# A change to a kernel

A Trainium2 kernel in Tile. Each change is traced through the code before it is run; then its result is given, and at the end why.

## The inputs

From the reference program:

~~~python
D_MODEL = 2048
BATCH = 1
SEQ = 256
DEPTH = 2
CHUNK = 64
Q_BLOCK = 128
N_MIXERS = 2
N_ATTN_LAYERS = (DEPTH + 1) // 2
N_GDN_LAYERS = DEPTH // 2
RMS_EPS = 1e-6
DIFF_HEADS = D_MODEL // 256
DIFF_HEAD_DIM = 128
DIFF_QK_DIM = 2 * DIFF_HEADS * DIFF_HEAD_DIM
DIFF_V_DIM = DIFF_HEADS * 2 * DIFF_HEAD_DIM
LAMBDA_STD = 0.1
GDN_HEAD_DIM = 128
GDN_QK_HEADS = D_MODEL // 128
GDN_V_HEADS = 2 * GDN_QK_HEADS
GDN_REPEAT = GDN_V_HEADS // GDN_QK_HEADS
GDN_KEY_DIM = GDN_QK_HEADS * GDN_HEAD_DIM
GDN_VALUE_DIM = GDN_V_HEADS * GDN_HEAD_DIM
GDN_CONV = 4
GDN_IN_DIM = 2 * GDN_KEY_DIM + 2 * GDN_VALUE_DIM + 2 * GDN_V_HEADS
D_FF = ((8 * D_MODEL // 3 + 127) // 128) * 128
FFN_CONV = 3
kernel_name = 'hybrid_diffattn_gdn_convffn'
_drawn_inputs = setup_inputs
def setup_inputs(seed: int = 0) -> dict:
    key = jax.random.key(seed)
    ks = jax.random.split(key, 24)
    f32 = jnp.float32
    def nrm(k, shape, scale):
        return jax.random.normal(k, shape, dtype=f32) * scale
    def gain(k, shape):
        return 1.0 + 0.02 * jax.random.normal(k, shape, dtype=f32)
    na, nb = N_ATTN_LAYERS, N_GDN_LAYERS
    dt = jnp.exp(jax.random.uniform(ks[16], (nb, GDN_V_HEADS), dtype=f32,
                                    minval=math.log(0.001), maxval=math.log(0.1)))
    return {
        'x': nrm(ks[0], (BATCH, SEQ, D_MODEL), 1.0),
        'mixer_norm': gain(ks[1], (DEPTH, D_MODEL)),
        'ffn_norm': gain(ks[2], (DEPTH, D_MODEL)),
        'diff_w_qkv': nrm(ks[3], (na, D_MODEL, 2 * DIFF_QK_DIM + DIFF_V_DIM), D_MODEL ** -0.5),
        'diff_q_norm': gain(ks[4], (na, DIFF_HEAD_DIM)),
        'diff_k_norm': gain(ks[5], (na, DIFF_HEAD_DIM)),
        'diff_lambda_q1': nrm(ks[6], (na, DIFF_HEAD_DIM), LAMBDA_STD),
        'diff_lambda_k1': nrm(ks[7], (na, DIFF_HEAD_DIM), LAMBDA_STD),
        'diff_lambda_q2': nrm(ks[8], (na, DIFF_HEAD_DIM), LAMBDA_STD),
        'diff_lambda_k2': nrm(ks[9], (na, DIFF_HEAD_DIM), LAMBDA_STD),
        'diff_subln': gain(ks[10], (na, 2 * DIFF_HEAD_DIM)),
        'diff_w_o': nrm(ks[11], (na, DIFF_V_DIM, D_MODEL), DIFF_V_DIM ** -0.5),
        'gdn_w_in': nrm(ks[12], (nb, D_MODEL, GDN_IN_DIM), D_MODEL ** -0.5),
        'gdn_conv_w': nrm(ks[13], (nb, GDN_CONV, 2 * GDN_KEY_DIM + GDN_VALUE_DIM), GDN_CONV ** -0.5),
        'gdn_A_log': jnp.log(jax.random.uniform(ks[14], (nb, GDN_V_HEADS), dtype=f32, minval=1.0, maxval=16.0)),
        'gdn_dt_bias': dt + jnp.log(-jnp.expm1(-dt)),
        'gdn_norm': gain(ks[15], (nb, GDN_HEAD_DIM)),
        'gdn_w_out': nrm(ks[17], (nb, GDN_VALUE_DIM, D_MODEL), GDN_VALUE_DIM ** -0.5),
        'ffn_w_up': nrm(ks[18], (DEPTH, D_MODEL, 2 * D_FF), D_MODEL ** -0.5),
        'ffn_conv_w': nrm(ks[19], (DEPTH, FFN_CONV, 2 * D_FF), FFN_CONV ** -0.5),
        'ffn_conv_b': nrm(ks[20], (DEPTH, 2 * D_FF), 0.02),
        'ffn_w_down': nrm(ks[21], (DEPTH, D_FF, D_MODEL), D_FF ** -0.5),
    }
def setup_inputs(seed=0):
    import zlib
    import numpy as np
    out = dict(_drawn_inputs(seed))
    spreads = {}
    factors = {'ffn_norm': 3.095,
     'diff_q_norm': 3.875,
     'diff_k_norm': 3.379,
     'diff_subln': 3.268,
     'gdn_norm': 6.932,
     'ffn_conv_b': 3.174}
    for name, (base, spread) in spreads.items():
        noise = np.random.default_rng([zlib.crc32(name.encode()), seed]).standard_normal(out[name].shape)
        drawn = base * np.exp(spread * noise) if base else spread * noise
        out[name] = __import__('jax').numpy.asarray(drawn.astype(out[name].dtype))
    for name, factor in factors.items():
        out[name] = (out[name] * factor).astype(out[name].dtype)
    return out
~~~

## The kernel

This version passes the check below. Parts that the changes do not touch are left out, as marked.

~~~python
import math
from collections import deque
from contextlib import ExitStack
import concourse.bass as bass
import concourse.tile as tile
from concourse import mybir
F32 = mybir.dt.float32
F32R = mybir.dt.float32r
AF = mybir.ActivationFunctionType
ALU = mybir.AluOpType
AX = mybir.AxisListType
PSUM = bass.MemoryType.PSUM
DATA = mybir.DependencyInfo(mybir.DependencyClass.Sync, mybir.DependencyReason.DATA)
P = 128
T = 256
D = 2048
KD = D // P
EPS = 1e-6
CK = 4
LNEXP = "natural_log_exp_and_others"
class Trunk:
    def __init__(self, ctx, tc):
        self.tc, self.nc = tc, tc.nc
        nc = self.nc
        self.bg = deque()
        self.cp = ctx.enter_context(tc.tile_pool(name="cp", bufs=1))
        self.wp = ctx.enter_context(tc.tile_pool(name="wp", bufs=2))
        self.sp = ctx.enter_context(tc.tile_pool(name="sp", bufs=2))
        self.dps = ctx.enter_context(tc.tile_pool(name="dps", bufs=2, space=PSUM))
        self.dr = ctx.enter_context(tc.tile_pool(name="dr", bufs=1, space=bass.MemoryType.DRAM))
        self.mps = ctx.enter_context(tc.tile_pool(name="mps", bufs=4, space=PSUM))
        self.ones = self.cp.tile([P, P], F32, tag="ones", name="ones")
        nc.vector.memset(self.ones, 1.0)
        self.eps = self.cp.tile([P, 1], F32, tag="eps", name="eps")
        nc.vector.memset(self.eps, EPS)
        self.x = self.cp.tile([P, KD, T], F32, tag="x", name="x")
        self.hs = self.cp.tile([P, KD * 2 * T], F32R, tag="h", name="h")
        self.h = self.rows(self.hs, KD)
        self.onesr = self.cp.tile([P, P], F32R, tag="onesr", name="onesr")
        nc.vector.tensor_copy(self.onesr, self.ones)
        self.squares = []
        self.ss = None
        nc.scalar.preload_act_table_set(LNEXP)
    def rows(self, t, n):
        return [t[:, k * 2 * T:(k + 1) * 2 * T].rearrange("p (i t) -> p i t", i=2) for k in range(n)]
    def mp(self):
        return self.mps.tile([P, 512], F32, tag="mp", name="mp")
    def spawn(self, gen):
        self.bg.append(gen)
    def tick(self):
        for g in list(self.bg):
            if next(g, self) is self:
                self.bg.remove(g)
    def weights(self, ap):
        nc = self.nc
        nk, n = ap.shape[1:]
        def tile_(tag, dt, bufs):
            t = self.wp.tile([P, CK * T], dt, tag=tag, name=tag, bufs=bufs)
            return t[:, :nk * n].rearrange("p (k n) -> p k n", n=n)
        raw, hi, lo = tile_("raw", F32, 3), tile_("whi", F32R, 4), tile_("wlo", F32R, 4)
        nc.sync.dma_start(raw, ap)
        nc.scalar.copy(hi, raw)
        nc.vector.tensor_tensor(lo, raw, hi.bitcast(F32), ALU.subtract)
        return hi, lo
    def chunks(self, kt, ck, first=0):
        c = [(k, min(ck, kt - k)) for k in range(0, kt, ck)]
        return [(0, first), (first, c[0][1] - first)] + c[1:] if first else c
    def banks(self):
        return self.dps.tile([P, 2, 2 * T], F32, tag="ps", name="ps")
    def dense(self, w, kt, acts, tiles=2, lead=0, wide=True):
        nc = self.nc
        ps = self.banks()
        n = 2 * T if wide else T
        for k0, nk in self.chunks(kt, CK, lead):
            hi, lo = self.weights(w[:, k0:k0 + nk, :])
            steps = [(k, c) for k in range(nk) for c in range(tiles)]
            if k0 + nk == kt:
                steps = [(k, c) for c in range(tiles) for k in range(nk)]
            for k, c in steps:
                a = acts(k0 + k)
                first, last = k0 + k == 0, k0 + k == kt - 1
                s = slice(c * P, (c + 1) * P)
                nc.tensor.matmul(ps[:, c, :n], hi[:, k, s], self.turns(a[:, :n // T, :]), start=first, stop=False)
                nc.tensor.matmul(ps[:, c, :T], lo[:, k, s], self.turns(a[:, :1, :]), start=False, stop=last and wide)
                if not wide:
                    nc.tensor.matmul(ps[:, c, :T], hi[:, k, s], self.turns(a[:, 1:, :]), start=False, stop=last)
            self.tick()
        return ps
    def turns(self, a):
        return a.rearrange("p i (q j) -> p i j q", q=2)
    def halves(self, ps):
        return [ps[:, :, i * T:(i + 1) * T].rearrange("p c (j q) -> p c q j", q=2) for i in range(2)]
    def merge(self, ps, u, pool=None):
        nc = self.nc
        n = u.shape[1]
        main, small = self.halves(ps[:, :n])
        v = "p c (q j) -> p c q j"
        if pool is None:
            r = self.rstd.rearrange("p (q j) -> p q j", q=2).unsqueeze(1).to_broadcast([P, n, 2, P])
            nc.vector.tensor_tensor(u.rearrange(v, q=2), main, r, ALU.mult)
            return
        t = pool.tile([P, 2, T], F32, tag="mt", name="mt", bufs=2)[:, :n]
        nc.scalar.copy(t.rearrange(v, q=2), small)
        nc.vector.tensor_tensor(u.rearrange(v, q=2), main, t.rearrange(v, q=2), ALU.add)
        nc.vector.tensor_tensor(u, u, self.rstd.unsqueeze(1).to_broadcast([P, n, T]), ALU.mult)
    def dense_tok(self, w, kt, acts):
        nc = self.nc
        ps = self.banks()
        for k0, nk in self.chunks(kt, CK // 2):
            hi, lo = self.weights(w[:, k0:k0 + nk, :])
            for k in range(nk):
                a = acts(k0 + k)
                first, last = k0 + k == 0, k0 + k == kt - 1
                for c in range(2):
                    ah, al = (a[:, i, c * P:(c + 1) * P] for i in range(2))
                    wh, wl = self.turns(hi[:, k:k + 1, :]), self.turns(lo[:, k:k + 1, :])
                    nc.tensor.matmul(ps[:, c, :], ah, wh, start=first, stop=False)
                    nc.tensor.matmul(ps[:, c, :], ah, wl, start=False, stop=False)
                    nc.tensor.matmul(ps[:, c, :], al, wh, start=False, stop=last)
            self.tick()
        return ps
    def h_acts(self, k):
        return self.h[k]
    def norm_tile(self, k, gcol):
        nc = self.nc
        xt = self.x[:, k, :]
        hi, lo = self.h[k][:, 0, :], self.h[k][:, 1, :]
        nc.scalar.mul(hi, xt, gcol)
        nc.vector.scalar_tensor_tensor(lo, xt, gcol, hi.bitcast(F32), ALU.mult, ALU.subtract)
        self.squares.append(k)
    def add_squares(self):
        nc = self.nc
        for k in self.squares:
            if self.ss is None:
                self.ss = self.sp.tile([P, T], F32, tag="ss", name="ss", bufs=1)
                nc.scalar.square(self.ss, self.x[:, k, :])
                continue
            sq = self.sp.tile([P, T], F32, tag="sq", name="sq", bufs=2)
            nc.scalar.square(sq, self.x[:, k, :])
            nc.vector.tensor_tensor(self.ss, self.ss, sq, ALU.add)
        self.squares = []
    def norm_stat(self, wait=1):
        nc = self.nc
        r = self.sp.tile([P, T + 2], F32, tag="rstd", name="rstd", bufs=1)
        self.rstd, self.rstdc = r[:, :T], r[:, T:]
        for _ in range(wait):
            yield
        self.add_squares()
        yield
        self.add_squares()
        ss, self.ss = self.ss, None
        ps = self.mp()
        nc.tensor.matmul(ps[:, :T], self.ones, ss, start=True, stop=True)
        for c in range(2):
            nc.tensor.matmul(ps[:, T + c:T + c + 1], ss[:, c * P:(c + 1) * P], self.ones[:, :1], start=True, stop=True)
        m = self.sp.tile([P, T + 2], F32, tag="sq", name="ms", bufs=2)
        nc.vector.tensor_scalar(m, ps[:, :T + 2], 1.0 / D, EPS, ALU.mult, ALU.add)
        nc.scalar.activation(r, m, AF.Ln)
        nc.scalar.activation(r, r, AF.Exp, scale=-0.5)
        nc.vector.tensor_tensor(m, m, r, ALU.mult)
        nc.vector.tensor_tensor(m, m, r, ALU.mult)
        nc.vector.tensor_scalar(m, m, -0.5, 1.5, ALU.mult, ALU.add)
        nc.vector.tensor_tensor(r, r, m, ALU.mult)
    def lnexp(self, inst):
        p = self.nc.scalar.preload_act_table_set(LNEXP)
        self.tc.add_manual_dep(p.ins, inst.ins.name, DATA)
        return self.tc.issue_after(p.ins)
    def conv(self, out, u, taps, bias):
        nc = self.nc
        n = len(taps)
        if bias is None:
            nc.scalar.mul(out, u, taps[n - 1])
        else:
            nc.scalar.activation(out, u, AF.Identity, bias=bias, scale=taps[n - 1])
        for j in range(1, n):
            nc.vector.scalar_tensor_tensor(
                out[:, j:], u[:, :T - j], taps[n - 1 - j], out[:, j:], ALU.mult, ALU.add)
    def rsqrt(self, out, ps, n):
        nc = self.nc
        nc.scalar.activation(out, ps, AF.Ln, bias=self.eps, scale=1.0 / n)
        nc.scalar.activation(out, out, AF.Exp, scale=-0.5)
    def split(self, out, a):
        self.nc.scalar.copy(out[:, 0], a)
        self.nc.vector.tensor_tensor(out[:, 1], a, out[:, 0].bitcast(F32), ALU.subtract)
    def total(self, out, parts):
        n = len(parts)
        for i, p in enumerate(parts):
            for j in range(2):
                last = self.nc.tensor.matmul(out, self.onesr, self.pairs(p[:, j]), start=i + j == 0, stop=i + j == n)
        return last
    def pairs(self, a):
        return a.rearrange("p c t -> p t c") if len(a.shape) == 3 else a.rearrange("p (c t) -> p t c", c=2)
    def apart(self, ps):
        return ps.rearrange("p (t c) -> p c t", c=2)
    def add_x(self, k, n, ps, wide=True):
        x = self.x[:, k:k + n, :].rearrange("p c (q j) -> p c q j", q=2)
        for part in self.halves(ps)[:1 + wide]:
            self.nc.vector.tensor_tensor(x, part, x, ALU.add)
    def add_out(self, blk, ps, done, wide=True):
        self.add_x(2 * blk, 2, ps, wide)
        if done:
            for c in range(2):
                done(2 * blk + c)
            self.add_squares()
    def project(self, w, kt, acts, done, final=False):
        n = KD // 2
        for b in range(n):
            ps = self.dense(w[b], kt, acts)
            if b < n - final:
                self.add_out(b, ps, done)
                continue
            for c in range(2):
                k = 2 * b + c
                self.add_x(k, 1, ps[:, c:c + 1])
                done(k)
    def ffn(self, w_up, w_down, nj, cols_ap, done, final=False):
        nc = self.nc
        self.spawn(self.norm_stat())
        with self.tc.tile_pool(name="fp", bufs=1) as fp:
            cols = fp.tile([P, 8 * nj + 64], F32, tag="fcols", name="fcols")[:, :8 * nj]
# ... lines 221 to 223 left out
            rows = self.rows(fp.tile([P, nj * 2 * T], F32R, tag="ac", name="ac"), nj)
            for j in range(nj):
                ps = self.dense(w_up[j], KD, self.h_acts)
                c = []
                u = fp.tile([P, 2, T], F32, tag="u", name="u", bufs=2)
                self.merge(ps, u, fp)
                for half in range(2):
                    o = fp.tile([P, T], F32, tag=f"cv{half}", name="cv", bufs=2)
                    c4 = [cols[:, t, half, j:j + 1] for t in range(4)]
                    self.conv(o, u[:, half, :], c4[:3], c4[3])
                    c.append(o)
                nc.scalar.activation(c[1], c[1], AF.Silu)
                a = c[0]
                nc.vector.tensor_tensor(a, c[0], c[1], ALU.mult)
                ac = rows[j]
                self.split(ac, a)
                acts.append(ac)
            self.project(w_down, nj, lambda k: acts[k], done, final)
    def attention(self, w_qk, w_v, w_o, nh, dist_ap, ident_ap, qg, kg, lvec, sub, start, done, lambda_init):
        nc, mp = self.nc, self.mp
        with self.tc.tile_pool(name="at", bufs=1) as at:
            self.spawn(self.norm_stat(3))
            qgs = at.tile([P, 1], F32, tag="qgs", name="qgs")
            subs = at.tile([P, 2], F32, tag="subs", name="subs")
            lp = at.tile([P, 2], F32, tag="lp", name="lp")
            nlam = at.tile([P, 1], F32, tag="nlam", name="nlam")
            dist = at.tile([P, 384], F32, tag="dist", name="dist")
            ident = at.tile([P, P], F32, tag="ident", name="ident")
            rng = [slice(0, P), slice(P, 384)]
            def prepare():
                for _ in range(5):
                    yield
                nc.sync.dma_start(dist, dist_ap)
                nc.sync.dma_start(ident, ident_ap)
                nc.vector.tensor_scalar(qgs, qg, P ** -0.5, None, ALU.mult)
                nc.vector.tensor_scalar(subs, sub, 1.0 - lambda_init, None, ALU.mult)
                for i in range(2):
                    nc.vector.tensor_tensor(
                        lp[:, i:i + 1], lvec[:, 2 * i:2 * i + 1], lvec[:, 2 * i + 1:2 * i + 2], ALU.mult)
                yield
                pl = mp()
                nc.tensor.matmul(pl[:, :2], self.ones, lp, start=True, stop=True)
                nc.scalar.activation(lp, pl[:, :2], AF.Exp)
                nc.vector.tensor_scalar(nlam, lp[:, 1:2], lp[:, 0:1], -lambda_init, ALU.subtract, ALU.add)
            self.spawn(prepare())
            def squares(r):
                sq = at.tile([P, 2, T], F32, tag="sq", name="sq", bufs=2)
                nc.scalar.square(sq, r)
                sp = at.tile([P, 2, 2, T], F32R, tag="sqp", name="sqp", bufs=3)
                self.split(sp, sq)
                return sp
            def normed(ps, gain):
                r = at.tile([P, 2, T], F32, tag="qkr", name="qkr", bufs=3)
                self.merge(ps, r, at)
                sq = squares(r)
                qn = at.tile([P, 2, T], F32, tag="qkn", name="qkn", bufs=4)
                def go():
                    yield
                    pn = mp()
                    self.total(pn, [sq])
                    ri = at.tile([P, 2, T], F32, tag="ri", name="ri", bufs=2)
                    self.rsqrt(ri, self.apart(pn), P)
                    nc.vector.scalar_tensor_tensor(qn, r, gain, ri, ALU.mult, ALU.mult)
                return qn, go()
            def weigh(h, qn, kn, go, aT):
                yield from go
                yield
                slope = 2.0 ** (-8.0 * (h + 1) / nh)
                l = at.tile([P, 2, 2], F32, tag="l", name="l", bufs=2)
                pr = []
                for s in range(2):
                    sc = mp()
                    nc.tensor.matmul(sc[:, rng[0]], qn[:, s, :P], kn[:, s, :P], start=True, stop=True)
                    nc.tensor.matmul(sc[:, rng[1]], qn[:, s, P:], kn[:, s, :], start=True, stop=True)
                    t = at.tile([P, 384], F32, tag="sc", name="sc", bufs=4)
                    nc.vector.scalar_tensor_tensor(t, dist, -slope, sc[:, :384], ALU.mult, ALU.add)
                    nm = at.tile([P, 2], F32, tag="nm", name="nm", bufs=4)
                    for c in range(2):
                        nc.vector.tensor_reduce(nm[:, c:c + 1], t[:, rng[c]], AX.X, ALU.max, negate=True)
                        nc.scalar.activation(t[:, rng[c]], t[:, rng[c]], AF.Exp, bias=nm[:, c:c + 1],
                                             accum_out=l[:, s, c:c + 1])
                    pr.append(t)
                nc.vector.reciprocal(l, l)
                nc.vector.tensor_scalar(l[:, 1, :], l[:, 1, :], nlam, None, ALU.mult)
                for c in range(2):
                    a, b = pr[0][:, rng[c]], pr[1][:, rng[c]]
                    nc.vector.tensor_scalar(a, a, l[:, 0, c:c + 1], None, ALU.mult)
                    nc.vector.scalar_tensor_tensor(a, b, l[:, 1, c:c + 1], a, ALU.mult, ALU.add)
                yield
                yield
                pt = mp()
                for i in range(3):
                    nc.tensor.transpose(pt[:, i * P:(i + 1) * P], pr[0][:, i * P:(i + 1) * P], ident)
                nc.vector.tensor_copy(aT, pt[:, :384])
            outs = []
            def values(h, v, aT):
# ... lines 320 to 330 left out
                ri = at.tile([P, 2, T], F32, tag="ri", name="ori", bufs=2)
                self.rsqrt(ri[:, 0, :].rearrange("p (c t) -> p c t", c=2), self.apart(pn[:, :T]), 2 * P)
                for e in range(2):
                    on = at.tile([P, T], F32, tag="on", name="on", bufs=2)
                    nc.vector.scalar_tensor_tensor(
                        on, po[:, e * T:(e + 1) * T], subs[:, e:e + 1], ri[:, 0, :], ALU.mult, ALU.mult)
                    ac = at.tile([P, 2, T], F32R, tag=f"ac{h}_{e}", name="ac")
# ... lines 338 to 340 left out
            for h in range(nh):
# ... lines 342 to 345 left out
                aT = at.tile([P, 384], F32, tag=f"aT{h}", name="aT")
                self.spawn(weigh(h, qn, kn, go, aT))
                aTs.append(aT)
            for h in range(0, nh, 2):
                pv = self.dense_tok(w_v[h // 2], KD, self.h_acts)
                v = at.tile([P, 2, 2 * T], F32, tag="v", name="v", bufs=2)
# ... lines 352 to 356 left out
    def await_(self, items, k):
        while len(items) <= k:
            self.tick()
        return items[k]
    def gdn(self, w_gate, w_in, w_z, w_out, nb, hb, gate_ap, const_ap, conv_col, ng, done):
        nc, tc, mp = self.nc, self.tc, self.mp
# ... lines 363 to 365 left out
        gv = 2 * gh
        with tc.tile_pool(name="gd", bufs=1) as gd:
            self.spawn(self.norm_stat())
            con = gd.tile([P, T], F32, tag="con", name="con")
            nc.sync.dma_start(con, const_ap[:, :T])
            ident, mask = con[:, :P], con[:, P:]
            early = gd.tile([P, 2 * T], F32, tag="qs", name="early", bufs=2)
            nc.sync.dma_start(early[:, :P], const_ap[:, T:])
            gp = gd.tile([P, 2, nv], F32, tag="gp", name="gp")
            nc.sync.dma_start(gp, gate_ap)
            TTs, Tas = [], []
            for i in range(2):
                TTs.append(gd.tile([P, 2 * gv, P], F32, tag=f"TT{i}", name="TT"))
                Tas.append(gd.tile([P, 2 * gv, 64], F32, tag=f"Ta{i}", name="Ta"))
# ... lines 380 to 384 left out
            def lin(ps):
                u = gd.tile([P, 2, T], F32, tag="u", name="u", bufs=1)
                self.merge(ps, u)
                return u
            def convs(u, tiles):
                c = gd.tile([P, 2, T], F32, tag="cv", name="cv", bufs=4)
                for i in range(2):
                    self.conv(c[:, i, :], u[:, i, :], [conv_col(t, tiles[i]) for t in range(4)], None)
                nc.scalar.activation(c, c, AF.Silu)
                return c
            def keys(hq, c, cc, b0, res):
                sq = gd.tile([P, 2, T], F32, tag="qs", name="qs", bufs=2)
                nc.scalar.square(sq, c)
                sp = gd.tile([P, 2, 2, T], F32R, tag="qp", name="qp", bufs=1)
                self.split(sp, sq)
                yield
                yield
                while "rows" not in gates:
                    yield
                gc = gates["col"]
                d = gd.tile([P, 2, 384], F32, tag="d", name="d", bufs=2)
                nc.sync.dma_start(d, gates["rows"][2 * hq:2 * hq + 2, :].unsqueeze(0).to_broadcast([P, 2, 384]))
                dv = d[:, :, :T].rearrange("p v (t c) -> p v t c", t=2)
                m4 = mask.unsqueeze(1).unsqueeze(1).to_broadcast([P, 2, 2, P])
                nc.vector.tensor_tensor(dv, dv, m4, ALU.add)
                pn = mp()
                with self.lnexp(self.total(pn, [sp])):
                    self.rsqrt(sq, self.apart(pn), 1)
                    for v in range(2):
                        for t, s in ((1, d[:, v, :P]), (0, d[:, v, P:])):
                            nc.scalar.activation(s, s, AF.Exp, bias=gc[:, t, 2 * hq + v:2 * hq + v + 1])
                nc.vector.tensor_tensor(c, c, sq, ALU.mult)
                q, k = c[:, 0, :], c[:, 1, :]
                yield
                yield
                prods = []
                for r in (k, q):
                    p = mp()
                    nc.tensor.matmul(p[:, :P], k[:, P:], r[:, P:], start=True, stop=True)
                    nc.tensor.matmul(p[:, P:384], k[:, :P], r, start=True, stop=True)
                    prods.append(p)
                lt = gd.tile([P, 2, 384], F32, tag="lt", name="lt", bufs=hb)
                qkt = gd.tile([P, 2, 384], F32, tag="qkt", name="qkt", bufs=hb)
                for v in range(2):
                    nc.vector.tensor_tensor(lt[:, v], prods[0][:, :384], d[:, v], ALU.mult)
                    nc.vector.scalar_tensor_tensor(
                        qkt[:, v], prods[1][:, :384], P ** -0.5, d[:, v], ALU.mult, ALU.mult)
                for v in range(2):
                    b = b0 + v
                    lv = lt[:, v, :T].rearrange("p (t c) -> p t c", t=2)
                    for r in quad:
                        nc.gpsimd.tensor_copy(
                            cc[r, :, 2 * b:2 * b + 2].rearrange("p c t -> p t c"), lv[r, :, r])
                    res.append((lt[:, v], qkt[:, v]))
            def invert(cc, lqs, inv):
                while len(lqs) < 2 * hb:
                    yield
                x = gd.tile([P, 32, 32], F32, tag="s4", name="X", bufs=3)
                nc.vector.transpose(x.rearrange(flat), cc.rearrange(flat))
                t = gd.tile([P, 32, 32], F32, tag="s4", name="Ti", bufs=3)
                nc.vector.tensor_scalar(t, x, -1.0, None, ALU.mult)
                nc.vector.memset(t.rearrange(flat)[:, ::33], 1.0)
                for j in range(1, 31):
                    m = 31 - j
                    tmp = gd.tile([P, T], F32, tag="tmp", name="tmp", bufs=1)
                    w = tmp[:, :m * j].rearrange("p (i c) -> p i c", c=j)
                    nc.vector.tensor_tensor(
                        w, x[:, j + 1:, j:j + 1].to_broadcast([P, m, j]),
                        t[:, j:j + 1, :j].to_broadcast([P, m, j]), ALU.mult)
                    nc.vector.tensor_tensor(t[:, j + 1:, :j], t[:, j + 1:, :j], w, ALU.subtract)
                    if j % 3 == 0:
                        yield
                ttc = gd.tile([P, 32, 32], F32, tag="s4", name="ttc", bufs=3)
                nc.vector.transpose(ttc.rearrange("p m i -> p i m"), t)
                tcc = gd.tile([P, 32, 32], F32, tag="s4", name="tcc", bufs=3)
                nc.vector.transpose(tcc.rearrange("p m c -> p c m"), t.rearrange("p i c -> p c i"))
                inv += [ttc, tcc]
            def levels(TT, Ta, lts, ttc, tcc, m0):
                nm = 2 * len(lts)
                ms = slice(m0, m0 + nm)
                lview = [lt[:, :T].rearrange("p (t c) -> p t c", t=2) for lt in lts]
                def small(n):
                    return mp()[:, :nm * n].rearrange("p (m c) -> p m c", m=nm)
                for s in (1, 3, 0, 2):
                    nc.gpsimd.tensor_copy(TT[quad[s], :, quad[s]], ttc[quad[s], ms, :])
                for s in range(2):
                    nc.gpsimd.tensor_copy(Ta[quad[s], :, quad[s]], tcc[quad[s], ms, :])
                pp = small(32)
                for m in range(nm):
                    for s in (0, 2):
                        nc.tensor.matmul(pp[quad[s + 1], m, :], lview[m // 2][quad[s], m % 2, quad[s + 1]],
                                         tcc[quad[s], m0 + m, :], start=True, stop=True)
                pc = gd.tile([P, 2 * gv, 32], F32, tag="tmp", name="pc", bufs=1)
                nc.vector.tensor_copy(pc[quad[1]], pp[quad[1]])
                nc.scalar.copy(pc[quad[3]], pp[quad[3]])
                yield
                px, py = small(32), small(32)
                for m in range(nm):
                    for s in (2, 0):
                        nc.tensor.matmul(px[quad[s], m, :], pc[quad[s + 1], m, :], ttc[quad[s + 1], m0 + m, :],
                                         start=True, stop=True)
                    nc.tensor.matmul(py[quad[1], m, :], TT[quad[1], m, quad[1]], pc[quad[1], m, :],
                                     start=True, stop=True)
                nc.vector.tensor_scalar(Ta[quad[1], :, quad[0]], py[quad[1]], -1.0, None, ALU.mult)
                for s in (0, 2):
                    nc.scalar.mul(TT[quad[s], :, quad[s + 1]], px[quad[s]], -1.0)
                yield
                pq = small(64)
                for m in range(nm):
                    nc.tensor.matmul(pq[64:, m, :], lview[m // 2][:64, m % 2, 64:], Ta[:64, m, :], start=True, stop=True)
                nc.vector.tensor_copy(Ta[64:], pq[64:])
                yield
                pz = small(64)
                for m in range(nm):
                    nc.tensor.matmul(pz[:64, m, :], Ta[64:, m, :], TT[64:, m, 64:], start=True, stop=True)
                nc.vector.tensor_scalar(TT[:64, :, 64:], pz[:64], -1.0, None, ALU.mult)
            def to_tokens(c, vt, g, ready):
                yield
                yield
                p = mp()
                for t in range(2):
                    for i in range(2):
                        nc.tensor.transpose(p[:, (2 * t + i) * P:(2 * t + i + 1) * P], c[:, i, t * P:(t + 1) * P], ident)
                nc.scalar.copy(vt[:, :, g:g + 2, :], p.rearrange("p (t v c) -> p t v c", t=2, v=2))
                ready.append(g)
            def group(gi, gr, lqs, inv, vt, ready, zts, acts):
                TT, Ta = TTs[gi % 2], Tas[gi % 2]
                n = 2 * len(gr)
                while len(inv) < 2:
                    yield
                yield
                sub = lqs[2 * gr[0]:2 * gr[-1] + 2]
                yield from levels(TT, Ta, [lt for lt, _ in sub], *inv, 4 * gr[0])
                while len(ready) < len(gr):
                    yield
                yield
                def prod(terms):
                    p = mp().rearrange("p (v c) -> p v c", c=P)
                    for v in range(n):
                        for i, (l, r) in enumerate(terms):
                            nc.tensor.matmul(p[:, v, :], l(v), r[:, v, :], start=i == 0, stop=i == len(terms) - 1)
                    return p[:, :n, :]
                w0 = gd.tile([P, gv, P], F32, tag="w0", name="w0", bufs=1)
                w1, r1 = vt[:, 0], vt[:, 1]
                nc.scalar.copy(w0[:, :n, :], prod([(lambda v: TT[:, 2 * v + 1, :], vt[:, 0])]))
                yield
                yield
# ... lines 532 to 536 left out
                s = gd.tile([P, 2, gv], F32, tag="os", name="os", bufs=2)
                os = []
                for t in range(2):
# ... lines 540 to 545 left out
                    sq = gd.tile([P, gv, P], F32, tag="qs", name="osq", bufs=2)
# ... lines 547 to 563 left out
                for v0 in range(0, n, 2):
# ... lines 565 to 569 left out
                    oc = gd.tile([P, 2, 2, T], F32R, tag="oc", name="oc", bufs=hb)
# ... lines 571 to 575 left out
            def out(b, acts):
                for blk in range(KD // 2):
                    ps = self.dense(w_out[b * (KD // 2) + blk], 2 * hb, lambda k: self.await_(acts, k), wide=False)
                    self.add_out(blk, ps, done if b == nb - 1 else None, False)
            pg = self.dense(w_gate, KD, self.h_acts, tiles=1, wide=False)
            self.spawn(self.gates(gd, pg, nv, gp, ident, early, gates))
            pend = None
            for b in range(nb):
                heads = range(b * hb, (b + 1) * hb)
                cc = gd.tile([P, 32, 32], F32, tag="s4", name="Cc", bufs=3)
# ... lines 586 to 589 left out
                for op, i in plan + [("v", i) for i in range(1, hb)]:
# ... lines 591 to 596 left out
                    elif op == "z":
                        gr = groups[i]
                        zt = zts[i] = gd.tile([P, 2, gv, P], F32, tag="vz", name="zt", bufs=4)
# ... lines 600 to 603 left out
                    else:
                        gi = i // gh
                        gr = groups[gi]
                        if i == gr[0]:
                            vt = gd.tile([P, 2, gv, P], F32, tag="vz", name="vt", bufs=4)
# ... lines 609 to 618 left out
    def gates(self, gd, pg, nv, gp, ident, early, res):
        nc, mp = self.nc, self.mp
        triu, rows = early[:, :P], early[:nv, P:]
        t0 = gd.tile([P, 4, 2, 64], F32, tag="vz", name="gt0", bufs=4)
        t1 = gd.tile([P, 4, 2, 64], F32, tag="vz", name="gt1", bufs=4)
        y, e, s, r, q = [t[:, :, :2 * nv] for t in (t0[:, 0], t0[:, 1], t0[:, 2], t0[:, 3], t1[:, 0])]
        w = t1[:, 1:3].rearrange("p a t c -> p a (t c)")
        lin = gd.tile([P, T], F32, tag="tmp", name="glin", bufs=1)
# ... lines 627 to 631 left out
        for t in range(2):
            nc.vector.tensor_scalar(y[:, t, :nv], pt[:, t, :nv], -1.0, None, ALU.mult)
            nc.vector.tensor_tensor(y[:, t, nv:], pt[:, t, nv:], gp[:, 1, :], ALU.add)
        nc.vector.scalar_tensor_tensor(e, y, -1.0, y, ALU.mult, ALU.min)
        nc.scalar.activation(e, e, AF.Exp)
        nc.vector.tensor_scalar(r, e, 2.0, None, ALU.add)
        nc.vector.reciprocal(r, r)
        nc.vector.tensor_tensor(s, e, r, ALU.mult)
        nc.vector.tensor_tensor(r, s, s, ALU.mult)
        nc.vector.tensor_scalar(q, r, 1.0 / 15, None, ALU.mult)
        for k in range(13, 1, -2):
            nc.vector.scalar_tensor_tensor(q, q, 1.0 / k, r, ALU.add, ALU.mult)
        nc.vector.scalar_tensor_tensor(q, q, 1.0, s, ALU.add, ALU.mult)
        nc.vector.tensor_scalar(y, y, 0.0, None, ALU.max)
        nc.vector.scalar_tensor_tensor(q, q, 2.0, y, ALU.mult, ALU.add)
        a = gd.tile([P, nv], F32, tag="ga", name="ga")
        nc.scalar.activation(a, gp[:, 0, :], AF.Exp)
        nc.gpsimd.memset(w, 0.0)
        for t in range(2):
            nc.vector.scalar_tensor_tensor(w[:, t, :nv], q[:, t, nv:], -1.0, a, ALU.mult, ALU.mult)
        yield
        yield
        yield
        pc = mp()[:, :2 * nv].rearrange("p (t h) -> p t h", t=2)
        nc.tensor.matmul(pc[:, 0, :], triu, w[:, 0, :nv], start=True, stop=True)
        nc.tensor.matmul(pc[:, 1, :], triu, w[:, 1, :nv], start=True, stop=False)
        nc.tensor.matmul(pc[:, 1, :], self.ones, w[:, 0, :nv], start=False, stop=True)
        col = gd.tile([P, 2, nv], F32, tag="gc", name="gc")
        nc.vector.scalar_tensor_tensor(col, pc, -1.0, q[:, :, :nv], ALU.mult, ALU.subtract)
        pr = mp()[:, :T]
        nc.tensor.matmul(pr[:, :P], w[:, 0, :], triu, start=True, stop=True)
        nc.tensor.matmul(pr[:, P:], w[:, 0, :], self.ones, start=True, stop=False)
# ... lines 664 to 666 left out
        res["rows"] = self.dr.tile([nv, 384], F32, tag="grow", name="grow")
        nc.sync.dma_start(res["rows"], rows)
        res["col"] = col
NH = 8
NJ = 43
NQ = 16
NB, HB = 4, 4
NV = 2 * NQ
def _tiles(a):
    return a.reshape(-1, P).T
# ... lines 677 to 688 left out
    def blocks(w, kt, starts):
        w = w.reshape(kt, P, -1)
        return np.stack([np.concatenate([w[:, :, a:a + n] for a, n in s], 2) for s in starts]).transpose(0, 2, 1, 3)
    def pairs(n):
        return [[(T * i, T)] for i in range(n)]
# ... lines 694 to 699 left out
    go = x["gdn_w_out"][0].reshape(NB, 2 * HB, P, D // T, T).transpose(0, 3, 2, 1, 4)
    up = [[(j * P, P), (ff + j * P, P)] for j in range(NJ)]
    q, k = np.arange(P)[:, None], np.arange(T)[None]
    dist = []
# ... lines 704 to 714 left out
    def turned(w):
        return w.reshape(*w.shape[:-1], T, 2).swapaxes(-1, -2).reshape(w.shape)
# ... lines 717 to 737 left out
def trunk_kernel(tc, a, out):
    nc = tc.nc
    with ExitStack() as ctx:
        t = Trunk(ctx, tc)
        n = a["cols"].shape[1]
        cols = t.cp.tile([P, n], F32, tag="cols", name="cols")
        nc.sync.dma_start(cols[:, :KD], a["cols"][:, :KD])
        parts = t.chunks(KD, CK, 1)
        def load():
            if parts:
                k, n = parts.pop(0)
                nc.scalar.dma_start(t.x[:, k:k + n, :], a["x"][:, k:k + n, :])
        load()
        pos = [0]
        def take(n):
            pos[0] += n
            return cols[:, pos[0] - n:pos[0]]
        def one(c, i):
            return c[:, i:i + 1]
        mixer, ffn = take(2 * KD), take(2 * KD)
        qg, kg, lvec, sub, ng = take(1), take(1), take(4), take(2), take(1)
        gconv = take(4 * 4 * NQ)
        def then(gain, layer):
            return lambda k: t.norm_tile(k, one(gain, layer * KD + k))
        starts = [k for k, _ in parts]
        begun = []
        def start(k):
            if len(begun) <= k:
                if k == 0 or k in starts:
                    load()
                if k == KD - 1:
                    nc.scalar.dma_start(cols[:, KD:], a["cols"][:, KD:])
                then(mixer, 0)(k)
                t.add_squares()
                begun.append(k)
            return t.h[k]
        t.attention(a["w_qk"], a["w_v"], a["w_o"], NH, a["dist"], a["const"][:, :P], qg, kg, lvec, sub, start, then(ffn, 0),
                    0.8 - 0.6 * math.exp(-0.3 * 0))
        t.ffn(a["w_up0"], a["w_down0"], NJ, a["fcols0"], then(mixer, 1))
        t.gdn(a["w_gate"], a["w_in"], a["w_z"], a["w_out"], NB, HB, a["gate"], a["const"],
              lambda tap, tile_: one(gconv, tap * 4 * NQ + tile_), ng, then(ffn, 1))
        t.ffn(a["w_up1"], a["w_down1"], NJ, a["fcols1"],
              lambda k: nc.sync.dma_start(out[:, k, :], t.x[:, k, :]), final=True)
def kernel(**inputs):
    import concourse.bacc as bacc
    from concourse.bass_utils import run_bass_kernel_spmd
    arrays = _layout(inputs)
    nc = bacc.Bacc("TRN2", target_bir_lowering=False, num_devices=1)
    aps = {k: nc.dram_tensor(k, v.shape, mybir.dt.from_np(v.dtype), kind="ExternalInput").ap()
           for k, v in arrays.items()}
    out = nc.dram_tensor("out", (P, KD, T), F32, kind="ExternalOutput").ap()
    with tile.TileContext(nc, schedule_with_timeline_sim=True) as tc:
        trunk_kernel(tc, aps, out)
    r = run_bass_kernel_spmd(nc, [arrays], core_ids=[0]).results[0]["out"]
    return r.transpose(1, 0, 2).reshape(1, D, T).transpose(0, 2, 1)
~~~

## The check

Each version is built for the chip and then run in the instruction-level simulator with its race detector on. The run must end, and the outputs must be finite and agree with the reference within bounds. A version can fail by a data race, a semaphore race, a deadlock, NaN or inf, wrong values, a read of memory that it has not written, or a refusal by the build. The simulator fills memory that was never written with NaN and refuses most reads of bytes that still belong to an earlier tile. Tile gives a tile its slot at its first write; tiles of one tag take their slots in the order in which the code first writes them, while other ready work may be reordered; a deadlock over slots is found when the kernel is built.

## Change 1, to the kernel above

~~~diff
--- before.py
+++ after.py
@@ -17,6 +17,7 @@
 KD = D // P
 EPS = 1e-6
 CK = 4
+WARM = 18
 LNEXP = "natural_log_exp_and_others"
 class Trunk:
     def __init__(self, ctx, tc):
@@ -40,6 +41,7 @@
         nc.vector.tensor_copy(self.onesr, self.ones)
         self.squares = []
         self.ss = None
+        self.stat = False
         nc.scalar.preload_act_table_set(LNEXP)
     def rows(self, t, n):
         return [t[:, k * 2 * T:(k + 1) * 2 * T].rearrange("p (i t) -> p i t", i=2) for k in range(n)]
@@ -57,9 +59,9 @@
         def tile_(tag, dt, bufs):
             t = self.wp.tile([P, CK * T], dt, tag=tag, name=tag, bufs=bufs)
             return t[:, :nk * n].rearrange("p (k n) -> p k n", n=n)
-        raw, hi, lo = tile_("raw", F32, 3), tile_("whi", F32R, 4), tile_("wlo", F32R, 4)
-        nc.sync.dma_start(raw, ap)
-        nc.scalar.copy(hi, raw)
+        raw, hi, lo = tile_("raw", F32, 4), tile_("whi", F32R, 4), tile_("wlo", F32R, 4)
+        self.loaded = nc.sync.dma_start(raw, ap)
+        self.cast = nc.scalar.copy(hi, raw)
         nc.vector.tensor_tensor(lo, raw, hi.bitcast(F32), ALU.subtract)
         return hi, lo
     def chunks(self, kt, ck, first=0):
@@ -90,7 +92,7 @@
         return a.rearrange("p i (q j) -> p i j q", q=2)
     def halves(self, ps):
         return [ps[:, :, i * T:(i + 1) * T].rearrange("p c (j q) -> p c q j", q=2) for i in range(2)]
-    def merge(self, ps, u, pool=None):
+    def merge(self, ps, u, pool=None, scaled=True):
         nc = self.nc
         n = u.shape[1]
         main, small = self.halves(ps[:, :n])
@@ -102,7 +104,10 @@
         t = pool.tile([P, 2, T], F32, tag="mt", name="mt", bufs=2)[:, :n]
         nc.scalar.copy(t.rearrange(v, q=2), small)
         nc.vector.tensor_tensor(u.rearrange(v, q=2), main, t.rearrange(v, q=2), ALU.add)
-        nc.vector.tensor_tensor(u, u, self.rstd.unsqueeze(1).to_broadcast([P, n, T]), ALU.mult)
+        if scaled:
+            self.scale(u)
+    def scale(self, u):
+        self.nc.vector.tensor_tensor(u, u, self.rstd.unsqueeze(1).to_broadcast([P, u.shape[1], T]), ALU.mult)
     def dense_tok(self, w, kt, acts):
         nc = self.nc
         ps = self.banks()
@@ -139,12 +144,28 @@
             nc.scalar.square(sq, self.x[:, k, :])
             nc.vector.tensor_tensor(self.ss, self.ss, sq, ALU.add)
         self.squares = []
-    def norm_stat(self, wait=1):
+    def first_squares(self, pool):
+        nc = self.nc
+        s2 = pool.tile([P, 2, T], F32, tag="s2", name="s2")
+        for k in range(0, KD, 2):
+            q2 = s2 if k == 0 else pool.tile([P, 2, T], F32, tag="sq", name="q2", bufs=2)
+            with self.tc.issue_after(self.cast.ins):
+                nc.scalar.square(q2, self.x[:, k:k + 2, :])
+            if k:
+                nc.vector.tensor_tensor(s2, s2, q2, ALU.add)
+            if k % 4:
+                yield
+        self.ss = self.sp.tile([P, T], F32, tag="ss", name="ss", bufs=1)
+        nc.vector.tensor_tensor(self.ss, s2[:, 0, :], s2[:, 1, :], ALU.add)
+        self.squares = []
+    def norm_stat(self, wait=1, pool=None):
         nc = self.nc
         r = self.sp.tile([P, T + 2], F32, tag="rstd", name="rstd", bufs=1)
         self.rstd, self.rstdc = r[:, :T], r[:, T:]
         for _ in range(wait):
             yield
+        if pool is not None:
+            yield from self.first_squares(pool)
         self.add_squares()
         yield
         self.add_squares()
@@ -152,15 +173,18 @@
         ps = self.mp()
         nc.tensor.matmul(ps[:, :T], self.ones, ss, start=True, stop=True)
         for c in range(2):
-            nc.tensor.matmul(ps[:, T + c:T + c + 1], ss[:, c * P:(c + 1) * P], self.ones[:, :1], start=True, stop=True)
+            last = nc.tensor.matmul(
+                ps[:, T + c:T + c + 1], ss[:, c * P:(c + 1) * P], self.ones[:, :1], start=True, stop=True)
         m = self.sp.tile([P, T + 2], F32, tag="sq", name="ms", bufs=2)
         nc.vector.tensor_scalar(m, ps[:, :T + 2], 1.0 / D, EPS, ALU.mult, ALU.add)
-        nc.scalar.activation(r, m, AF.Ln)
-        nc.scalar.activation(r, r, AF.Exp, scale=-0.5)
+        with self.lnexp(last):
+            self.root = nc.scalar.activation(r, m, AF.Ln)
+            nc.scalar.activation(r, r, AF.Exp, scale=-0.5)
         nc.vector.tensor_tensor(m, m, r, ALU.mult)
         nc.vector.tensor_tensor(m, m, r, ALU.mult)
         nc.vector.tensor_scalar(m, m, -0.5, 1.5, ALU.mult, ALU.add)
         nc.vector.tensor_tensor(r, r, m, ALU.mult)
+        self.stat = True
     def lnexp(self, inst):
         p = self.nc.scalar.preload_act_table_set(LNEXP)
         self.tc.add_manual_dep(p.ins, inst.ins.name, DATA)
@@ -242,7 +266,7 @@
     def attention(self, w_qk, w_v, w_o, nh, dist_ap, ident_ap, qg, kg, lvec, sub, start, done, lambda_init):
         nc, mp = self.nc, self.mp
         with self.tc.tile_pool(name="at", bufs=1) as at:
-            self.spawn(self.norm_stat(3))
+            self.spawn(self.norm_stat(4, at))
             qgs = at.tile([P, 1], F32, tag="qgs", name="qgs")
             subs = at.tile([P, 2], F32, tag="subs", name="subs")
             lp = at.tile([P, 2], F32, tag="lp", name="lp")
@@ -253,8 +277,9 @@
             def prepare():
                 for _ in range(5):
                     yield
-                nc.sync.dma_start(dist, dist_ap)
-                nc.sync.dma_start(ident, ident_ap)
+                with self.tc.issue_after(self.loaded.ins):
+                    nc.sync.dma_start(dist, dist_ap)
+                    nc.sync.dma_start(ident, ident_ap)
                 nc.vector.tensor_scalar(qgs, qg, P ** -0.5, None, ALU.mult)
                 nc.vector.tensor_scalar(subs, sub, 1.0 - lambda_init, None, ALU.mult)
                 for i in range(2):
@@ -274,17 +299,23 @@
                 return sp
             def normed(ps, gain):
                 r = at.tile([P, 2, T], F32, tag="qkr", name="qkr", bufs=3)
-                self.merge(ps, r, at)
-                sq = squares(r)
+                self.merge(ps, r, at, False)
                 qn = at.tile([P, 2, T], F32, tag="qkn", name="qkn", bufs=4)
-                def go():
+                def finish():
+                    self.scale(r)
+                    return squares(r)
+                sq = finish() if self.stat else None
+                def go(sq):
+                    while not self.stat:
+                        yield
+                    sq = sq or finish()
                     yield
                     pn = mp()
                     self.total(pn, [sq])
                     ri = at.tile([P, 2, T], F32, tag="ri", name="ri", bufs=2)
                     self.rsqrt(ri, self.apart(pn), P)
                     nc.vector.scalar_tensor_tensor(qn, r, gain, ri, ALU.mult, ALU.mult)
-                return qn, go()
+                return qn, go(sq)
             def weigh(h, qn, kn, go, aT):
                 yield from go
                 yield
@@ -397,13 +428,20 @@
                 nc.scalar.square(sq, c)
                 sp = gd.tile([P, 2, 2, T], F32R, tag="qp", name="qp", bufs=1)
                 self.split(sp, sq)
+                def fetch():
+                    d = gd.tile([P, 2, 384], F32, tag="lt", name="lt", bufs=hb)
+                    nc.sync.dma_start(d, gates["rows"][2 * hq:2 * hq + 2, :].unsqueeze(0).to_broadcast([P, 2, 384]))
+                    return d
+                d = fetch() if "rows" in gates else None
                 yield
                 yield
                 while "rows" not in gates:
                     yield
+                if d is None:
+                    d = fetch()
+                    yield
+                    yield
                 gc = gates["col"]
-                d = gd.tile([P, 2, 384], F32, tag="d", name="d", bufs=2)
-                nc.sync.dma_start(d, gates["rows"][2 * hq:2 * hq + 2, :].unsqueeze(0).to_broadcast([P, 2, 384]))
                 dv = d[:, :, :T].rearrange("p v (t c) -> p v t c", t=2)
                 m4 = mask.unsqueeze(1).unsqueeze(1).to_broadcast([P, 2, 2, P])
                 nc.vector.tensor_tensor(dv, dv, m4, ALU.add)
@@ -423,12 +461,12 @@
                     nc.tensor.matmul(p[:, :P], k[:, P:], r[:, P:], start=True, stop=True)
                     nc.tensor.matmul(p[:, P:384], k[:, :P], r, start=True, stop=True)
                     prods.append(p)
-                lt = gd.tile([P, 2, 384], F32, tag="lt", name="lt", bufs=hb)
+                lt = d
                 qkt = gd.tile([P, 2, 384], F32, tag="qkt", name="qkt", bufs=hb)
                 for v in range(2):
-                    nc.vector.tensor_tensor(lt[:, v], prods[0][:, :384], d[:, v], ALU.mult)
                     nc.vector.scalar_tensor_tensor(
                         qkt[:, v], prods[1][:, :384], P ** -0.5, d[:, v], ALU.mult, ALU.mult)
+                    nc.vector.tensor_tensor(lt[:, v], prods[0][:, :384], d[:, v], ALU.mult)
                 for v in range(2):
                     b = b0 + v
                     lv = lt[:, v, :T].rearrange("p (t c) -> p t c", t=2)
@@ -452,7 +490,7 @@
                         w, x[:, j + 1:, j:j + 1].to_broadcast([P, m, j]),
                         t[:, j:j + 1, :j].to_broadcast([P, m, j]), ALU.mult)
                     nc.vector.tensor_tensor(t[:, j + 1:, :j], t[:, j + 1:, :j], w, ALU.subtract)
-                    if j % 3 == 0:
+                    if j % 3:
                         yield
                 ttc = gd.tile([P, 32, 32], F32, tag="s4", name="ttc", bufs=3)
                 nc.vector.transpose(ttc.rearrange("p m i -> p i m"), t)
@@ -474,7 +512,7 @@
                     for s in (0, 2):
                         nc.tensor.matmul(pp[quad[s + 1], m, :], lview[m // 2][quad[s], m % 2, quad[s + 1]],
                                          tcc[quad[s], m0 + m, :], start=True, stop=True)
-                pc = gd.tile([P, 2 * gv, 32], F32, tag="tmp", name="pc", bufs=1)
+                pc = gd.tile([P, 2 * gv, 32], F32, tag="pc", name="pc", bufs=2)
                 nc.vector.tensor_copy(pc[quad[1]], pp[quad[1]])
                 nc.scalar.copy(pc[quad[3]], pp[quad[3]])
                 yield
@@ -512,6 +550,7 @@
                 n = 2 * len(gr)
                 while len(inv) < 2:
                     yield
+                yield
                 yield
                 sub = lqs[2 * gr[0]:2 * gr[-1] + 2]
                 yield from levels(TT, Ta, [lt for lt, _ in sub], *inv, 4 * gr[0])
@@ -645,7 +684,8 @@
         nc.vector.tensor_scalar(y, y, 0.0, None, ALU.max)
         nc.vector.scalar_tensor_tensor(q, q, 2.0, y, ALU.mult, ALU.add)
         a = gd.tile([P, nv], F32, tag="ga", name="ga")
-        nc.scalar.activation(a, gp[:, 0, :], AF.Exp)
+        with self.tc.issue_after(self.root.ins):
+            nc.scalar.activation(a, gp[:, 0, :], AF.Exp)
         nc.gpsimd.memset(w, 0.0)
         for t in range(2):
             nc.vector.scalar_tensor_tensor(w[:, t, :nv], q[:, t, nv:], -1.0, a, ALU.mult, ALU.mult)
@@ -746,9 +786,12 @@
         def load():
             if parts:
                 k, n = parts.pop(0)
-                nc.scalar.dma_start(t.x[:, k:k + n, :], a["x"][:, k:k + n, :])
+                nc.sync.dma_start(t.x[:, k:k + n, :], a["x"][:, k:k + n, :])
         load()
         pos = [0]
+        warm = t.mp()
+        for _ in range(WARM):
+            nc.tensor.matmul(warm[:, :P], t.onesr, t.onesr, start=True, stop=True)
         def take(n):
             pos[0] += n
             return cols[:, pos[0] - n:pos[0]]
@@ -766,9 +809,9 @@
                 if k == 0 or k in starts:
                     load()
                 if k == KD - 1:
-                    nc.scalar.dma_start(cols[:, KD:], a["cols"][:, KD:])
+                    with tc.issue_after(t.loaded.ins):
+                        nc.sync.dma_start(cols[:, KD:], a["cols"][:, KD:])
                 then(mixer, 0)(k)
-                t.add_squares()
                 begun.append(k)
             return t.h[k]
         t.attention(a["w_qk"], a["w_v"], a["w_o"], NH, a["dist"], a["const"][:, :P], qg, kg, lvec, sub, start, then(ffn, 0),
~~~

### Trace

1. Inventory, in diff order.
- `WARM = 18` and `self.stat = False` are new.
- `weights`: tag `raw` goes from 3 to 4 slots, and `self.loaded` and `self.cast` are kept.
- `merge`: the `rstd` multiply becomes optional and moves to `scale`.
- `first_squares` is new: tags `s2` and `sq` of pool `at`, then `ss`.
- `norm_stat` gets `pool`, `lnexp(last)`, `self.root` and `self.stat`.
- Attention: `norm_stat(4, at)`, `issue_after` on the `dist` and `ident` loads, deferred scaling in `normed`.
- `keys`: `d` now lives in tag `lt`, is fetched earlier, and the products are written in place.
- `invert`: yields on `if j % 3:`.
- `pc`: own tag with 2 slots.
- `group`: one more yield.
- `gates`: the Exp is placed behind `self.root`.
- `trunk_kernel`: `x` and `cols` loads move to sync, warm matmuls are added, `t.add_squares()` is dropped.

2. Space for `raw` and `s2`.
- cp: 512+4+16384+32768+512+1316 = 51496 (`cols` has 329 columns by the `take` calls).
- wp: 12 × 4096 = 49152. sp: 1024+2064+1032 = 4120. Shared total: 104768.
- `at`, printed tiles: dist 1536, ident 512, s2 2048, sq 4096, sqp 12288, qkr 6144, qkn 8192, ri 4096, mt 4096, sc 6144, aT 12288, v 8192, on 2048, ac 32768, small ones 88, giving 104536. The sum is 209304.
- The Trainium skill's SBUF page gives about 208 KiB usable, so about 3500 bytes remain. Rounding the few small tiles to 32 bytes costs a few hundred. Left-out attention lines could add a tag; none is visible.
- `fp`: 88064+4096+4096+4096+1632 = 101984, sum 206752, which fits.
- `gd`: `d` gives back 2 × 3072 = 6144. With groups of two heads (`prod` puts n × 128 ≤ 512 in one bank) `pc` is 1024 × 2 = 2048, and `raw` adds 4096. Net change is 0.

3. Warm matmuls. `warm` is one `mp` bank written 18 times by TensorE, each with `start=True`, and never read. `onesr` was written by `tensor_copy` beforehand. PSUM still holds 4 dps banks plus 4 mps banks. The 18 writes share one row tile and stay in TensorE order.

4. Does `first_squares` read `x` before its load is issued in code?
- `parts` is (0,1),(1,3),(4,4),(8,4),(12,4). The first `load()` takes (0,1); `start(0)`, `start(1)`, `start(4)` and `start(8)` take the rest.
- `norm_stat(4, at)` yields on ticks 1 to 4, and `first_squares` starts on tick 5. Even with no lead chunk, four ticks pass the fourth chunk, so every load precedes the squares.
- Tick 5 does k=0,2; tick 6 k=4,6; tick 7 k=8,10; tick 8 k=12,14; tick 9 forms `ss`. All 16 columns are counted once.
- `norm_tile` queued 0..15 in `self.squares`, and `self.squares = []` drops them before the following `add_squares()`. There is no double count. `x` is first changed in `project`, far later.

5. Slots of that sum. Each `q2` is written and added before the yield, so two `sq` slots serve. `s2` has one tile. The new edges run from `self.cast` to later squares on ScalarE, backward in code order, and the `with` block contains no yield.

6. Is `rstd` read before it is written?
- Tick 10 traces the matmuls, Ln, Exp and refinement, then sets `self.stat = True`.
- The first two dense calls end near ticks 5 and 9 with `stat` False, so `merge(..., False)` touches no `rstd` and `sq` is None.
- `go` holds on `while not self.stat`, then `finish()` scales `r` once and squares it. `norm_stat` was spawned first, so on tick 10 it is traced ahead of `go`.
- Third call, about tick 13: `stat` True, `finish()` runs at once, and `sq or finish()` keeps the tile, given ordinary truthiness. No path scales twice.
- `qkr` has 3 slots, with two `r` alive at tick 10. How the two `go` generators are joined is left out.

7. `lnexp(last)`: the table preload waits for the last statistics matmul, and Ln and Exp follow it on ScalarE. No producer of `last` needs them. `self.root` exists by tick 3 of the gate projection, before `gates` is spawned. `t.loaded` exists when `start(15)` runs, since `weights` precedes `acts`. `cols[:, KD:]` is traced before `prepare` reads `qg` on tick 6.

8. Is `d` destroyed too early?
- The new order is `qkt[:, v]` from `prods[1]` and `d[:, v]`, then `lt[:, v]` = `prods[0]` × `d[:, v]` onto the same elements. The second read of `d` is the in-place one, same access pattern. The values match the old ones. Each instruction has one PSUM input.
- `gates` sets `rows`, issues its DMA and sets `col` in the same step, so a fetch sees a traced writer.

9. Can heads enter `res` out of order, as `lqs` is indexed by position? Let rows appear at tick R. A waiting head 0 fetches at R and proceeds at R+2. A head first run at s ≥ R proceeds at s+2 and stands later in `bg`. If head 0 starts at a and R falls at a+1, it proceeds at a+4; head 1 starts no sooner than a+4 and proceeds at a+6 or later. Order holds.

10. Slots of `lt`: 4 per block, read in `levels` (`pq`). Group 1 passes `inv` and two yields, then does pp, px, pq: tick 5 after spawn when `inv` is ready. If it is spawned at its first v operation, `v3` and the next block's first key projection give at least 8 ticks before the next fetch. A later read would at least delay that DMA, though `levels` needs no data from the new tile.

11. Slots of `s4`, 3 of them: Cc, X, Ti, ttc, tcc per block.
- Suspicion: would a slower `invert` let the next Cc be written before tcc? Cc', Ti and ttc would then fill the slots while tcc waits, and Ti is freed only by tcc: a cycle.
- Keys of the fourth head finish on tick 5, and `invert` starts on tick 5 or 6. j=1..30 with `j % 3` nonzero gives 20 yields (10 before), so tcc comes at about tick 26.
- Work after the last key projection: four v calls of 4 ticks make 16, and two z calls of 8 ticks (16 k tiles, 2 per chunk) make 16, together 32 if both z calls follow. 32 exceeds 26.
- The exact `plan` and the place of the pending `out` are left out, so this margin rests on that reading.

12. `pc`. Group 0 may read `pc` while group 1 has allocated its own; two slots cover both, and `tmp` is left to `invert` and `glin`. The extra yield reorders nothing within a group.

13. Weighing. No printed line gives a race, a stale read or a wrong value. The riskiest new access is the in-place product in `lt`, closed by writing `qkt[:, v]` first. The residual risks are the `s4` order of step 11, with a deadlock at build if `plan` is short, and the about 3500 bytes of step 2. The forecast is a pass.

Verdict before the run: it passes the check (chance of passing: 84 in 100).

### Result

The version passed the check. It also gave the right result on a Trainium2 chip.

## Why change 1 passed

A near version deadlocked:

~~~text
DeadlockException: Deadlock detected!
Tile d_12904 (needed by I-12905, InstDMACopy from kernel.py::433) is waiting for a slot of tag 'd' (without tag= or offset=, a tile's tag is its name) of pool 'gd' (bufs=2); all of that tag's slots are held by d_12406, d_12690.
Tile tcc_12268 (needed by I-12269, InstStreamTranspose from kernel.py::498) is waiting for a slot of tag 's4' of pool 'gd' (bufs=3); all of that tag's slots are held by Cc_12167, Ti_11386, ttc_12266.
Tile qp_12687 (needed by I-12688, InstTensorCopy from kernel.py::207) is waiting for a slot of tag 'qp' (without tag= or offset=, a tile's tag is its name) of pool 'gd' (bufs=1); all of that tag's slots are held by qp_12403.
[cut]
~~~

From that version to this one (the hunks that bear on the fault; 5 others are left out):

~~~diff
--- before.py
+++ after.py
@@ -491,5 +491,5 @@
                         t[:, j:j + 1, :j].to_broadcast([P, m, j]), ALU.mult)
                     nc.vector.tensor_tensor(t[:, j + 1:, :j], t[:, j + 1:, :j], w, ALU.subtract)
-                    if True:
+                    if j % 3:
                         yield
                 ttc = gd.tile([P, 32, 32], F32, tag="s4", name="ttc", bufs=3)
~~~

The place most open to failure is tag `s4`, three slots. Each block writes Cc, X, Ti, ttc and tcc in turn, and slots follow first writes in code order. The `yield` in `invert` sets how many ticks pass before tcc is written.

The near version had `if True:`, 30 yields for j=1..30. Its message shows tcc_12268 waiting while Cc_12167, Ti_11386 and ttc_12266 hold all three slots. By its id, that Cc comes after Ti and before ttc, so it is likely the next block's. Ti is released only after tcc is transposed from it. ttc is read in `levels`, which starts from both entries of `inv`. The next Cc is released only after its own X, later in the tag's order than tcc. That closes the cycle. The waits on `d` and `qp` likely follow from it.

Here `if j % 3:` gives 20 yields, so tcc comes ten ticks sooner, about tick 26 instead of 36 after the fourth head's keys are spawned. The printed calls suggest 32 ticks before the next block, between the two, but `plan` is left out. The deciding rule, a slot at first write in code order, is Tile's stated rule; the message confirms the full tag. The other five hunks were not run separately.

The trace in hindsight. Step 11 decided it: it named the exact holders, "Cc', Ti and ttc", with tcc waiting, before any message showed them, and recounted 20 yields against 10. Recounted: `at` 104536, shared 104768, remainder about 3500 bytes; statistics traced on tick 10; 4 × 4 + 2 × 8 = 32.

Step 11's margin rested on the left-out `plan` and pending `out`; step 2's fit on left-out attention tiles, and its `pc` size on an unprinted group size; step 6 on the unseen joining of the two `go` generators; step 10's eight ticks on the same `plan`. The pass settles that `s4` does not deadlock and that the space suffices.

To carry over. When the yields of a background generator change, count the ticks to its last first write in each shared tag, and compare them with the ticks until the next block first writes that tag; if the next block gets there first, see whether the held slots can be freed without the waiting tile.
